# A change to a kernel

A Trainium2 kernel in raw Bass. Each change is traced through the code before it is run; then its result is given, and at the end why.

## The inputs

From the reference program:

~~~python
D_MODEL = 1024
BATCH = 1
SEQ = 256
DEPTH = 2
HEAD_DIM = 64
N_HEADS = D_MODEL // HEAD_DIM
N_HEADS_A = N_HEADS // 2
N_KV_A = N_HEADS_A // 4
N_HEADS_B = N_HEADS - N_HEADS_A
D_FF = 4 * D_MODEL
GRID_W = 64
AXIAL_THETA = 10000.0
ROPE_THETA = 500000.0
ROPE_DIM = HEAD_DIM // 4
BLOCK_Q = 128
DILATED_PATTERNS = ((128, 1), (512, 4), (2048, 16))
NORM_EPS = 1e-6
NEG_INF = -1e30
QA_W = N_HEADS_A * HEAD_DIM
KVA_W = N_KV_A * HEAD_DIM
QB_W = N_HEADS_B * HEAD_DIM
IN_W = QA_W + 2 * KVA_W + 3 * QB_W
MIX_W = QA_W + QB_W
D_MIX = D_MODEL
A_HEADS = (3 * D_MIX) // (8 * HEAD_DIM)
A_WIDTH = A_HEADS * HEAD_DIM
IDX_HEADS = 4
IDX_DIM = HEAD_DIM
DSA_TOPK_MAX = 256
B_HEADS = D_MIX // (4 * HEAD_DIM)
B_QK_DIM = HEAD_DIM // 2
B_WIDTH = B_HEADS * HEAD_DIM
SUBLN_EPS = 1e-5
C_HEADS = A_HEADS
C_WIDTH = C_HEADS * HEAD_DIM
MOBA_BLOCK = 256
MOBA_TOPK = 3
ROPE_FRACTION = 4
MAX_POS_OFFSET = 1024
Q_BLOCK = 128
MOBA_Q_BLOCK = 32
D_FF_2 = 2816
N_EXPERTS = 8
TOP_K_EXPERTS = 2
def setup_inputs(seed=0):
    out = dict(first_inputs(seed))
    for name, value in second_inputs(seed + 1).items():
        if name != "x":
            out[name + "_2"] = value
    return out
def setup_inputs(seed=0):
    import zlib
    import numpy as np
    out = dict(_drawn_inputs(seed))
    spreads = {}
    factors = {'q_norm': 4.516,
     'k_norm': 4.526,
     'out_norm_a': 2.868,
     'out_norm_b': 3.338,
     'diff_lambda_2': 8.0,
     'diff_subln_2': 8.0,
     'b_ada_2': 2.916,
     'g_attn_2': 8.0,
     'g_ffn_2': 7.713,
     'g_final_2': 5.496}
    for name, (base, spread) in spreads.items():
        noise = np.random.default_rng([zlib.crc32(name.encode()), seed]).standard_normal(out[name].shape)
        drawn = base * np.exp(spread * noise) if base else spread * noise
        out[name] = __import__('jax').numpy.asarray(drawn.astype(out[name].dtype))
    for name, factor in factors.items():
        out[name] = (out[name] * factor).astype(out[name].dtype)
    return out
~~~

## The kernel

This version passes the check below. Parts that the changes do not touch are left out, as marked.

~~~python
from contextlib import ExitStack
import itertools
import numpy as np
import concourse.bass as bass
from concourse import mybir
F32 = mybir.dt.float32
F32R = mybir.dt.float32r
I32 = mybir.dt.int32
ALU = mybir.AluOpType
ACT = mybir.ActivationFunctionType
AX = mybir.AxisListType
P = 128
D = 1024
SEQ = 256
TT = SEQ // P
KC = D // P
DEPTH = 2
# ... lines 18 to 45 left out
TILE = 2048
RAW = 4
# ... lines 48 to 52 left out
COL = 512
PIECE = 2048
NPIECE = ADA // PIECE
# ... lines 56 to 64 left out
CONST_W = _n
G_NORM1, G_NORM2, G_OUT, G_ATTN, G_FFN, G_C = 0, 16, 32, 48, 64, 80
NG = 88
S_RAW = RAW * TILE
# ... lines 69 to 75 left out
SCRATCH = 8192
X_LAM, X_ANG, X_WR, X_POS, X_LAMS = 512, 1024, 1280, 1408, 1424
C_RT = TT * IN2
def constants():
    f = np.float32
    out = np.zeros((P, CONST_W), f)
# ... lines 82 to 115 left out
class Tiles:
    def __init__(self, pooled):
        self.t, self.i, self.start, self.at = 0, 0, 0, 0
# ... lines 119 to 122 left out
    def stage(self, raw=RAW, split=SPLIT):
        self.last = {(self.i - 1 - k) % self.split: self.t - 1 - k for k in range(min(self.split, self.i - self.at))}
        self.i, self.raw, self.split, self.start, self.at = 0, raw, split, self.t, 0
    def mark(self):
        self.start = self.t
    def before_split(self):
        if not self.looping and self.i - self.at < self.split:
            return self.last.get(self.i % self.split)
        return self.t - self.split
    def before_raw(self):
        return self.t - self.raw if self.looping or self.i - self.at >= self.raw else None
# ... lines 134 to 156 left out
def build(nc, A, out):
    ctx = ExitStack()
    with ctx:
        def sb(name, shape, dt=F32):
            return ctx.enter_context(nc.sbuf_tensor(name, shape, dt))
        def sem(name):
            return ctx.enter_context(nc.semaphore(name))
# ... lines 164 to 168 left out
        slab = sb("slab", [P, S_RAW + SCRATCH])
# ... lines 170 to 173 left out
        const = sb("const", [P, CONST_W])
# ... lines 175 to 184 left out
        wr_hi = sb("wr_hi", [P, KC, NE], F32R)
        wr_lo = sb("wr_lo", [P, KC, NE], F32R)
        stat = sb("stat", [P, 3, 28])
        att = sb("att", [P, 4, 20, TT])
        half = sb("half", [P, 1])
        flag = sb("flag", [1, 1], I32)
        def k_(name, *shape):
            o, w = _at[name]
            a = const[:, o:o + w]
            if len(shape) == 2:
                a = a.rearrange("p (a b) -> p a b", a=shape[0])
            return a
        ident, ones, before, iota = k_("ident"), k_("ones"), k_("before"), k_("iota")
        def scr(o, n, *shape):
            a = slab[:, S_RAW + o:S_RAW + o + n]
            if len(shape) == 2:
                a = a.rearrange("p (a b) -> p a b", a=shape[0])
            if len(shape) == 3:
                a = a.rearrange("p (a b c) -> p a b c", a=shape[0], b=shape[1])
            return a
        def raw(s):
            return slab[:, s * TILE:(s + 1) * TILE]
        csilu = sb("csilu", [P, KC])
        lam = scr(X_LAM, DEPTH * 4 * 32, DEPTH, 4 * 32)
        ang = scr(X_ANG, 4 * TT * 12, 4, TT * 12)
        posf = scr(X_POS, TT)
        lgT = slab[0:NE, S_RAW + X_YE:S_RAW + X_YE + SEQ]
        lams = scr(X_LAMS, 4 * DEPTH)
        wr = scr(X_WR, KC * NE, KC, NE)
        rt = big[:, C_RT:C_RT + 14 * TT * NE].rearrange("p (i t e) -> p i t e", i=14, t=TT)
        prj = big[:, 0:TT * IN2].rearrange("p (t n) -> p t n", t=TT)
        htf = scr(X_HTF, KC * SEQ, KC, SEQ)
        qkT = scr(X_QKT, 17 * SEQ, 17, SEQ)
        bank = [ctx.enter_context(nc.psum_tensor(f"bank{i}", [P, COL], F32)) for i in range(8)]
        gates = nc.dram_tensor("gates", (DEPTH, P, 2, D), F32, kind="Internal").ap()
        w_loaded = [sem(f"w_loaded{i}") for i in range(6)]
        hi_done, lo_dve, lo_pool = sem("hi_done"), sem("lo_dve"), sem("lo_pool")
        w_used = sem("w_used")
        c_in, r_in, v_in = sem("c_in"), sem("r_in"), sem("v_in")
        x_in = sem("x_in")
        row_in, row_used = sem("row_in"), sem("row_used")
        gc_t, gc_d = sem("gc_t"), sem("gc_d")
        sin_a, sin_d, sin_h = sem("sin_a"), sem("sin_d"), sem("sin_h")
        lam_s, lam_e = sem("lam_s"), sem("lam_e")
        half_d = sem("half_d")
        ss_done, ms_done, rstd_done, xn_done = sem("ss_done"), sem("ms_done"), sem("rstd_done"), sem("xn_done")
        tp_done, tpe_done, hh_done, hl_done = sem("tp_done"), sem("tpe_done"), sem("hh_done"), sem("hl_done")
        pge_done, ksq_done = sem("pge_done"), sem("ksq_done")
        xu_done, xp_done = sem("xu_done"), sem("xp_done")
        tab_done = sem("tab_done")
        rope_b_done, rope_q_done, rope_k_done = sem("rope_b_done"), sem("rope_q_done"), sem("rope_k_done")
        rope_i_done, rope_c_done, rope_a_done = sem("rope_i_done"), sem("rope_c_done"), sem("rope_a_done")
        qt_done, qte_done = sem("qt_done"), sem("qte_done")
        sc_done, mx_done, ex_done, nrm_done = sem("sc_done"), sem("mx_done"), sem("ex_done"), sem("nrm_done")
        pta_t, pta_done, ptb_t, ptb_done = sem("pta_t"), sem("pta_done"), sem("ptb_t"), sem("ptb_done")
        av_done, ysq_done, yh_done, yl_done = sem("av_done"), sem("ysq_done"), sem("yh_done"), sem("yl_done")
        ys_done = sem("ys_done")
        yd_copied, yd_normed, yd_t, ydh_done, ydl_done = (sem("yd_copied"), sem("yd_normed"), sem("yd_t"), sem("ydh_done"),
                                                          sem("ydl_done"))
        ix_done, ixe_done = sem("ix_done"), sem("ixe_done")
        dve_chain = sem("dve_chain")
        act_done, sq_done = sem("act_done"), sem("sq_done")
        ht_done, hidh_done, hidl_done = sem("ht_done"), sem("hidh_done"), sem("hidl_done")
        ada_in = [sem(f"ada_in{i}") for i in range(NPIECE)]
        ada_used, ada_t, ada_e, gate_out = sem("ada_used"), sem("ada_t"), sem("ada_e"), sem("gate_out")
        lg_done, rex_done, sel_done, cnt_done = sem("lg_done"), sem("rex_done"), sem("sel_done"), sem("cnt_done")
        g_done, gt_t, gt_e, ga_done = sem("g_done"), sem("gt_t"), sem("gt_e"), sem("ga_done")
        gf_done, gh_done, gl_done = sem("gf_done"), sem("gh_done"), sem("gl_done")
        ye_done, st_done, ma_done = sem("ye_done"), sem("st_done"), sem("ma_done")
        moved = sem("moved")
        acc_zero, lgt_done, lge_done = sem("acc_zero"), sem("lgt_done"), sem("lge_done")
        flag_done, out_done = sem("flag_done"), sem("out_done")
        LAYERS = range(2 * DEPTH)
        BLOCK1, BLOCK2 = range(DEPTH), range(DEPTH, 2 * DEPTH)
        IN_TILES1 = ([(c, COL, 4 * a, 4) for c in (QB1, KB1, QA1) for a in range(2)] + [(KA1, 2 * P, 0, KC)]
                     + [(VB1, COL, 4 * a, 4) for a in range(2)])
# ... lines 261 to 264 left out
        def in_tiles(l):
            return IN_TILES1 if l < DEPTH else IN_TILES2
        def tiles_in(l):
            return len(in_tiles(l))
# ... lines 269 to 281 left out
        def width_of(l, k):
            return in_tiles(l)[k][1] * in_tiles(l)[k][3] if k < tiles_in(l) else TILE
# ... lines 284 to 335 left out
        FA, FB, SC, OB = (4, 5), (6, 7), (0, 1, 2), 3
# ... lines 337 to 346 left out
        def w_in_of(l):
            return (A["w_in"] if l < DEPTH else A["w_in_2"])[l % DEPTH].rearrange("(k p) n -> p k n", p=P)
        def w_out_of(l):
            return (A["w_out"] if l < DEPTH else A["w_out_2"])[l % DEPTH].rearrange("(k p) n -> p k n", p=P)
# ... lines 351 to 368 left out
        def expert_ring(ring, i, p, t0, loads0, ahead=2):
            done = MT * p + ahead
            ring.t, ring.i, ring.raw, ring.split = t0 + i * (2 * MT) + done, done, MORE_RAW, 3
            ring.at = 0 if isinstance(i, int) and i == 0 and p == 0 and t0 == ring.start else -MORE_RAW
            ring.loads = [c + i * (2 * MT // MORE_RAW) + sum(k % MORE_RAW == s for k in range(done))
                          for s, c in enumerate(loads0)]
# ... lines 375 to 391 left out
        def gate_mul(dve, at, ntt, src, dst, banks):
            for t in range(ntt):
                dve.wait_ge(act_done, at + t + 1)
                dve.tensor_tensor(scr(dst + t * F_GATED, F_GATED), scr(src + t * F_GATED, F_GATED),
# ... lines 396 to 398 left out
        def _(sp):
            ring = Tiles(POOLED)
            def lo_wait(t):
                if ring.by_pool(t):
                    sp.wait_ge(lo_pool, ring.ranked(t) + 1)
                else:
                    sp.wait_ge(lo_dve, FREE_RAW + ring.ranked(t) + 1)
            def all_lo():
# ... lines 407 to 409 left out
                sp.wait_ge(lo_dve, FREE_RAW + ring.ranked(a) + 1)
                pool_lo(b)
            def pool_lo(t):
                sp.wait_ge(lo_pool, sum(k <= t for k in POOLED))
# ... lines 414 to 416 left out
            def tile(parts):
# ... lines 418 to 421 left out
                for dst, src in parts(raw(s)):
                    sp.dma_start(dst, src).then_inc(w_loaded[s], 16)
            def block_of(w, c, n, k0, nk):
                def parts(r):
                    d = r[:, 0:nk * n].rearrange("p (k n) -> p k n", k=nk)
                    for b in range(2):
                        o = b * nk // 2
                        yield d[:, o:o + nk // 2, :], w[:, k0 + o:k0 + o + nk // 2, bass.ds(c, n)]
                tile(parts)
            def cols(w, c, n):
                for a in range(2):
                    block_of(w, c, n, 4 * a, 4)
            def gated(wg, wu, c):
                for a in range(2):
                    def parts(r, a=a):
                        d = r.rearrange("p (k b n) -> p k b n", k=4, b=2)
                        for b, w in enumerate((wg, wu)):
                            yield d[:, :, b, :], w[:, 4 * a:4 * a + 4, bass.ds(c, F_GATED)]
                    tile(parts)
            def rows(w, r0, n):
                for b in range(n):
                    def parts(r, b=b):
                        d = r.rearrange("p (i n) -> p i n", i=2)
                        for i in (1, 0):
                            yield d[:, i:i + 1, :], w[:, bass.ds(r0 + 2 * b + i, 1), :]
                    tile(parts)
            def ada_piece(l, k, n):
                to = scr(X_ADA + n * PIECE, PIECE)
                at = NPIECE * (9 * l + k) + n
                if not isinstance(at, int) or at >= NPIECE:
                    sp.wait_ge(ada_used, at - NPIECE + 1)
                if isinstance(k, int) and k == KC:
                    sp.dma_start(to[0:1, :], A["b_ada_2"][l:l + 1, n * PIECE:(n + 1) * PIECE]).then_inc(ada_in[n], 16)
                else:
                    src = A["w_ada_2"][l].rearrange("(k p) n -> p k n", p=P)
                    sp.dma_start(to.unsqueeze(1), src[:, bass.ds(k, 1), n * PIECE:(n + 1) * PIECE]).then_inc(ada_in[n], 16)
            def row(src, n):
                if n:
# ... lines 460 to 480 stand in the diff
                    row(gates[m, :, 0, :], nrow)
                    nrow += 1
                for c, a in OUT_TILES:
                    block_of(w_out_of(l), c * COL, COL, 4 * a, 4)
                if l < DEPTH:
                    w1 = A["w_mlp_in"][l].rearrange("(k p) n -> p k n", p=P)
                    w2 = A["w_mlp_out"][l].rearrange("(r p) n -> p r n", p=P)
                    J = steps(l)
                    ring.mark()
                    cols(w1, 0, F_UP)
                    sp.wait_ge(av_done, UNIT0[l] + UNITS[l])
                    for n in range(NPIECE):
                        ada_piece(l, 0, n)
                    pool_lo(FF0[l] + 1)
                    with sp.Fori(0, J - 1) as j:
                        ring.enter(j, 4)
                        cols(w1, j * F_UP + F_UP, F_UP)
                        ada_piece(l, j + 1, 0)
                        rows(w2, j * 4, 1)
                        ada_piece(l, j + 1, 1)
                        rows(w2, j * 4 + 2, 1)
                        ada_piece(l, j + 1, 2)
                    ring.leave(J - 1)
                    rows(w2, 4 * (J - 1), 2)
                    for n in range(NPIECE):
                        ada_piece(l, KC, n)
                    if l == DEPTH - 1:
                        sp.wait_ge(rope_k_done, DEPTH)
                        row(A["final_norm"].rearrange("(a n) -> a n", a=1).broadcast_to([P, D]), nrow)
                        nrow += 1
                elif l < MOE:
                    wg = A["w_ff_gate_2"][0].rearrange("(k p) n -> p k n", p=P)
                    wu = A["w_ff_up_2"][0].rearrange("(k p) n -> p k n", p=P)
                    wd = A["w_ff_down_2"][0].rearrange("(r p) n -> p r n", p=P)
# ... lines 515 to 518 left out
                    with sp.Fori(0, J - 1) as j:
# ... lines 520 to 527 left out
                else:
                    stage(MORE_RAW)
                    def expert_loads(t0, loads0, n0):
                        def weights(e):
                            return [A[n][0, bass.ds(e, 1)].rearrange("a (k p) n -> p (a k) n", p=P)
                                    for n in ("w_exp_gate_2", "w_exp_up_2", "w_exp_down_2")]
                        def body(i, p, n, first, last):
                            wg, wu, wd = weights(2 * i + p)
                            expert_ring(ring, i, p, t0, loads0)
                            def step(j, norm=False):
                                gated(wg, wu, j * F_GATED + F_GATED)
                                if norm:
                                    sp.wait_ge(sc_done, 2 * (UNIT0[l] + UNITS[l]))
# ... lines 541 to 549 left out
                            expert_steps(sp, ring, lambda j: final(j) if isinstance(j, int) else step(j))
                        ring.t, ring.i, ring.loads = t0, 0, list(loads0)
                        ring.at = 0 if t0 == ring.start else -MORE_RAW
                        gated(*weights(0)[:2], 0)
                        each_expert(sp, n0, body)
# ... lines 555 to 557 left out
                    sp.wait_ge(flag_done, 1)
                    full = sp.value_load(flag[0:1, 0:1], min_val=0, max_val=SEQ)
                    with sp.If(full > P):
                        expert_loads(*expert_after(t0, loads0), NE)
            row(A["g_final_2"].rearrange("(a n) -> a n", a=1).broadcast_to([P, D]), nrow)
            for t in range(TT):
                sp.wait_ge(xn_done, NORMED + t + 1)
                sp.dma_start(out[0, t * P:(t + 1) * P, :], h[:, t, :]).then_inc(out_done, 16)
            sp.wait_ge(out_done, 16 * TT)
        @block.gpsimd
        def _(pool):
            roots = [0]
            def root(o, n):
                roots[0] += 1
                pool.wait_ge(ms_done, roots[0])
                pool.tensor_tensor(stat[:, 2, o:o + n], stat[:, 1, o:o + n], half[:, 0:1].broadcast_to([P, n]), ALU.pow).then_inc(rstd_done, 1)
            def norm_roots():
                for t in range(TT):
                    roots[0] += 1
                    pool.wait_ge(ms_done, roots[0])
                    pool.tensor_tensor(stat[:, 2, t:t + 1], stat[:, 1, t:t + 1], half[:, 0:1], ALU.pow).then_inc(rstd_done, 1)
            for l in range(DEPTH):
                pool.dma_start(qkg[:, l, 0, :], A["q_norm"][l:l + 1, :].broadcast_to([P, HD])).then_inc(v_in, 16)
                pool.dma_start(qkg[:, l, 1, :], A["k_norm"][l:l + 1, :].broadcast_to([P, HD])).then_inc(v_in, 16)
                pool.dma_start(subg[:, l, :], A["diff_subln_2"][l:l + 1, :].broadcast_to([P, HD])).then_inc(v_in, 16)
                pool.dma_start(lam[:, l, :], A["diff_lambda_2"][l:l + 1].rearrange("a b c -> a (b c)").broadcast_to([P, 4 * 32])
                             ).then_inc(v_in, 16)
            with nc.allow_non_contiguous_dma(reason="256 positions"):
                pool.dma_start(posi[:, :].unsqueeze(2), A["positions_2"].rearrange("a (t p) -> p t a", p=P)).then_inc(v_in, 16)
            pool.dma_start(wr[:, :, :], A["w_router_2"][0].rearrange("(k p) e -> p k e", p=P)).then_inc(v_in, 16)
            def lo(t, q, n=TILE):
                pool.wait_ge(hi_done, t + 1)
                for b in range(4):
                    o = slice(b * n // 4, (b + 1) * n // 4)
                    ins = pool.tensor_tensor(w_lo[:, q, o], raw(q)[:, o], w_hi[:, q, o].bitcast(F32), ALU.subtract)
                ins.then_inc(lo_pool, 1)
            def lo_of(l, *ks):
                for k in ks:
                    lo(TILE0[l] + k, (SLOT0[l] + k) % RAW, width_of(l, k))
            def ff_lo(l):
                for k in range(2):
                    q = (SLOT0[l] + tiles_in(l) + len(OUT_TILES) + k) % RAW if l < DEPTH else k
# ... lines 600 to 606 stand in the diff
                for i in range(2):
                    g = qkg[:, l, i, :]
                    pool.tensor_tensor(g_tables[:, 2 * i], cos, g.unsqueeze(1).broadcast_to([P, TT, HD]), ALU.mult)
                    for t in range(TT):
                        gb = g.rearrange("p (b d) -> p b d", b=2)
                        sb_ = sin[:, t, :].rearrange("p (b d) -> p b d", b=2)
                        to = g_tables[:, 2 * i + 1, t].rearrange("p (b d) -> p b d", b=2)
                        for o, w in ((0, 16), (16, 0)):
                            ins = pool.tensor_tensor(to[:, :, o:o + 16], sb_[:, :, o:o + 16], gb[:, :, w:w + 16], ALU.mult)
                ins.then_inc(tab_done, 1)
            pool.wait_ge(half_d, 1)
            for l in LAYERS:
                if l == 0:
                    norm_roots()
                if l != DEPTH:
                    lo_of(l, 0, 1)
                if l:
                    norm_roots()
                if l < DEPTH:
                    gain_tables(l)
                    lo_of(l, 6, 7, 8)
                    root(8, HA * TT)
                    root(24, KVA * TT)
                    lo_of(l, 9, 10, 11, 12)
                    root(2, TT)
                    ff_lo(l)
                    root(4, TT)
                else:
                    lo_of(l, 5, 6, 7, 8, 9, 10, 11, 12, 13, 14)
                    root(8, TT * B2)
                    lo_of(l, 15, 16)
                    if l == MOE:
                        pool.wait_ge(av_done, UNIT0[l] + UNITS[l])
                        pool.memset(big[:, 0:TT * D], 0.0).then_inc(acc_zero, 1)
# ... lines 641 to 656 left out
        def _(dve):
# ... lines 658 to 692 left out
            def turn(gain, shift):
                m = turned[0]
                turned[0] += 1
                for k in range(KC):
                    src = bank[k // 2][:, (k % 2) * SEQ:(k % 2 + 1) * SEQ]
                    dve.wait_ge(tp_done, KC * m + k - k % 2 + 2)
                    if shift is None:
                        dve.tensor_scalar(htf[:, k, :], src, gain(k), None, ALU.mult).then_inc(tpe_done, 1)
                    else:
                        dve.tensor_scalar(htf[:, k, :], src, gain(k), shift(k), ALU.mult, ALU.add).then_inc(tpe_done, 1)
                for b in range(2):
                    ks = slice(4 * b, 4 * b + 4)
                    dve.wait_ge(hh_done, 2 * m + b + 1)
                    dve.tensor_tensor(hT_lo[:, ks, :], htf[:, ks, :], hT_hi[:, ks, :].bitcast(F32), ALU.subtract
                                      ).then_inc(hl_done, 1)
            def gain_of(at):
                return lambda k: gcol[:, at + k:at + k + 1]
            def gated_gain(l, which):
                return lambda k: modg[:, l, which, k:k + 1]
            def shift_of(l, v):
                return lambda k: modcol[:, l, KC * v + k:KC * v + k + 1]
            def x_update(c, gated_, src, wait):
                wait()
                for t in range(TT):
                    at = x[:, t, c * COL:(c + 1) * COL]
                    if gated_:
                        tmp = scr(X_SP + t * COL, COL)
                        link(dve.tensor_tensor(tmp, src(t), rowg[:, c * COL:(c + 1) * COL], ALU.mult))
                        ins = dve.tensor_tensor(at, tmp, at, ALU.add)
                    else:
                        ins = dve.tensor_tensor(at, src(t), at, ALU.add)
                    if c == D // COL - 1:
                        updated(ins)
            def updated(ins):
                updates[0] += 1
                ins.then_inc(xu_done, 1)
            mark(dve.memset(half[:, :], -0.5))
            dve.memset(stat[:, :, :], 0.0).then_inc(lo_dve, FREE_RAW)
            dve.memset(ang[:, :, :], 0.0).then_inc(w_used, FREE_SPLIT)
            dve.wait_ge(lo_dve, FREE_RAW)
            dve.wait_ge(w_used, FREE_SPLIT)
            dve.wait_ge(dve_chain, 1)
            dve.nop().then_inc(half_d, 1)
            dve.nop().then_inc(pge_done, FREE_BANKS)
            dve.wait_ge(gc_t, 1)
            dve.tensor_copy(gcol[:, :], bank[7][:, 0:NG]).then_inc(gc_d, 1)
# ... lines 739 to 745 stand in the diff
                dve.wait_ge(dve_chain, n_chain[0])
                big_f = 12582912.0
                link(dve.tensor_scalar(ang[:, 1], ang[:, 0], float(1 / (2 * np.pi)), None, ALU.mult))
                link(dve.tensor_scalar(ang[:, 1], ang[:, 1], big_f, None, ALU.add))
                link(dve.tensor_scalar(ang[:, 1], ang[:, 1], big_f, None, ALU.subtract))
                p1 = 6.28125
                p2 = float(np.float32(round((2 * np.pi - p1) * 2 ** 21) / 2 ** 21))
                p3 = float(2 * np.pi - p1 - p2)
                for part in (p1, p2, p3):
                    link(dve.scalar_tensor_tensor(ang[:, 0], ang[:, 1], -part, ang[:, 0], ALU.mult, ALU.add))
                pi = float(np.float32(3.1415925))
                link(dve.tensor_scalar(ang[:, 0], ang[:, 0], pi, -pi, ALU.min, ALU.max))
                dve.tensor_scalar(ang[:, 1], ang[:, 0], 0.5, None, ALU.mult).then_inc(sin_a, 1)
                dve.wait_ge(sin_h, 2)
                link(dve.tensor_tensor(ang[:, 3], ang[:, 3], ang[:, 3], ALU.mult))
                link(dve.tensor_scalar(ang[:, 3], ang[:, 3], -2.0, 1.0, ALU.mult, ALU.add))
                for tab, o, n in ((rope64, 0, 8), (rope32, 8, 4)):
                    for t in range(TT):
                        a = 12 * t + o
                        mark(dve.tensor_copy(tab[:, 0, t, 0:n], ang[:, 3, a:a + n]))
                        mark(dve.tensor_copy(tab[:, 0, t, n:2 * n], ang[:, 3, a:a + n]))
                        mark(dve.tensor_scalar(tab[:, 1, t, 0:n], ang[:, 2, a:a + n], -1.0, None, ALU.mult))
                        mark(dve.tensor_copy(tab[:, 1, t, n:2 * n], ang[:, 2, a:a + n]))
                dve.wait_ge(dve_chain, n_chain[0])
                dve.nop().then_inc(sin_d, 1)
                for l in range(DEPTH):
                    v = lam[:, l, :].rearrange("p (a b n) -> p a b n", a=2, b=2)
                    link(dve.tensor_tensor(v[:, :, 0, :], v[:, :, 0, :], v[:, :, 1, :], ALU.mult))
                    r = dve.tensor_reduce(lams[:, 2 * l:2 * l + 2], v[:, :, 0, :], AX.X, ALU.add)
                    r.then_inc(lam_s, 1)
                dve.wait_ge(lam_e, 1)
                for l in range(DEPTH):
                    start = 0.8 - 0.6 * float(np.exp(-0.3 * l))
                    link(dve.tensor_tensor(nlam[:, l:l + 1], lams[:, 5 + 2 * l:6 + 2 * l], lams[:, 4 + 2 * l:5 + 2 * l], ALU.subtract))
# ... lines 780 to 800 left out
            def heads_of(src, heads, d):
                return prj[:, :, src:src + heads * d].rearrange("p t (h d) -> p t h d", h=heads)
# ... lines 803 to 805 left out
            for l in LAYERS:
# ... lines 807 to 809 left out
                if l == DEPTH:
                    dve.wait_ge(ada_e, 5 * DEPTH)
                    for d in range(DEPTH):
                        for which, v, at in ((0, 1, G_ATTN), (1, 3, G_FFN)):
                            mark(dve.scalar_tensor_tensor(modg[:, d, which, :], modcol[:, d, KC * v:KC * v + KC], 1.0,
                                                          gcol[:, at + KC * d:at + KC * d + KC], ALU.add, ALU.mult))
                    settle()
                if l < DEPTH:
                    turn(gain_of(G_NORM1 + KC * m), None)
# ... lines 819 to 826 left out
                def masked_max(u):
                    for s in range(2):
# ... lines 829 to 834 left out
                        for t in range(TT):
                            to = sp_set(s, u)[:, t]
                            src = bank[SC[j % 3]][:, t * SEQ:(t + 1) * SEQ]
                            least = att[:, 1, j, t:t + 1]
                            if l < DEPTH and u >= B1:
                                a = 2 * (u - B1) + s
                                dve.tensor_scalar(to, src, nrq[:, a, t:t + 1], -TAKEN, ALU.mult, ALU.min, accum_out=least
                                                  ).then_inc(mx_done, 1)
                            else:
# ... lines 844 to 849 left out
                                dve.tensor_tensor_reduce(to, src, mask[:, t], -SCALE32 if is_diff(l, u) else -SCALE, -TAKEN,
# ... lines 851 to 871 left out
                def y_low(u):
                    k, half_ = y_chunk(l, u), bank[OB][:, (u % 2) * SEQ:(u % 2 + 1) * SEQ]
                    dve.wait_ge(yh_done, pairs_before(l, u) + 1)
                    if l < DEPTH:
                        hi_, lo_ = (hid_hi, hid_lo) if u < B1 else (hT_hi, hT_lo)
                        dve.scalar_tensor_tensor(lo_[:, k % 4, :], half_, gcol[:, G_OUT + KC * m + k:G_OUT + KC * m + k + 1],
# ... lines 878 to 880 left out
                if l < DEPTH:
# ... lines 882 to 893 left out
                    def axial_parts(src, heads, i, tmp):
                        v, w = heads_of(src, heads, HD), tmp.rearrange("p t (h d) -> p t h d", h=heads)
# ... lines 896 to 938 left out
                    def add_part(c, banks, o, used, last):
                        dve.wait_ge(w_used, FREE_SPLIT + T0 + tiles_in(l) + used + 1)
                        for t in range(TT):
                            at = x[:, t, c * COL:(c + 1) * COL]
                            ins = dve.scalar_tensor_tensor(at, bank[banks[t]][:, :], stat[:, 2, o + t:o + t + 1], at, ALU.mult, ALU.add)
# ... lines 944 to 971 left out
                else:
                    def doubled(src, o, signal):
                        link(dve.tensor_copy(h[:, :, o:o + HD], prj[:, :, src:src + HD]))
                        dve.tensor_copy(h[:, :, o + HD:o + 2 * HD], prj[:, :, src:src + HD]).then_inc(signal, 1)
# ... lines 976 to 1034 left out
                    def diff_low():
                        dve.wait_ge(ydh_done, m + 1)
                        src = bank[4][:, :].rearrange("p (k n) -> p k n", k=2)
                        dve.tensor_tensor(hT_lo[:, 3:5, :], src, hT_hi[:, 3:5, :].bitcast(F32), ALU.subtract).then_inc(ydl_done, 1)
# ... lines 1039 to 1083 left out
                if l < DEPTH:
                    turn(gain_of(G_NORM2 + KC * m), None)
                else:
                    turn(gated_gain(m, 1), shift_of(m, 2))
                def hid_lo_part(at, t, n, b):
                    dve.wait_ge(hidh_done, at + t + 1)
                    src = b[:, 0:n * P].rearrange("p (f n) -> p f n", f=n)
                    o = slice(t * P, (t + 1) * P)
                    dve.tensor_tensor(hid_lo[:, 0:n, o], src, hid_hi[:, 0:n, o].bitcast(F32), ALU.subtract
                                      ).then_inc(hidl_done, 1)
                if l < DEPTH:
                    def ada(k, n):
# ... lines 1096 to 1098 left out
                        at = 9 * l + k
                        dve.wait_ge(ada_in[n], 16 * (at + 1))
                        if isinstance(k, int) and k == 0:
                            ins = dve.tensor_scalar(acc, w, c, None, ALU.mult)
                        else:
                            dve.wait_ge(ada_used, NPIECE * (at - 1) + n + 1)
# ... lines 1105 to 1226 left out
                def add_output(n):
                    dve.wait_ge(st_done, n + 1)
                    for t in range(TT):
                        for c in range(2):
                            at = acc[:, t, c * COL:(c + 1) * COL]
                            dve.wait_ge(ma_done, 4 * n + 1)
                            dve.tensor_tensor(at, bank[4 + 2 * t + c][:, :], at, ALU.add).then_inc(ma_done, 1)
# ... lines 1234 to 1255 left out
                    each_expert(dve, n0, body)
                    add_output(n0 + NE - 1)
                loads0 = [0] * MORE_RAW
                experts(t0, loads0, 0)
                full = dve.value_load(flag[0:1, 0:1], min_val=0, max_val=SEQ)
                dve.wait_ge(ma_done, 1 + 4 * NE)
                with dve.If(full > P):
                    dve.tensor_scalar(pos, pos, -float(P), None, ALU.add).then_inc(moved, 1)
                    dve.wait_ge(moved, 1)
                    expert_ring(ring, NE // 2, 0, t0, loads0, 0)
                    lo()
                    lo()
                    experts(t0 + NE * MT, loads0, NE)
                    dve.wait_ge(ma_done, 1 + 8 * NE)
                rows_used[0] += 1
                dve.wait_ge(row_in, 16 * rows_used[0])
                for t in range(TT):
                    ins = dve.tensor_tensor(acc[:, t, :], acc[:, t, :], rowg[:, :], ALU.mult)
                    link(ins)
                    if t == TT - 1:
                        dve.nop().then_inc(row_used, 1)
                    updated(dve.tensor_tensor(x[:, t, :], acc[:, t, :], x[:, t, :], ALU.add))
            rows_used[0] += 1
            dve.wait_ge(row_in, 16 * rows_used[0])
            norm(h)
        @block.scalar
        def _(act):
            ring = Tiles(POOLED)
            def hi(n=TILE):
                prev = ring.before_split()
                t, s, q, k = ring.next()
                act.wait_ge(w_loaded[s], 32 * k)
                if prev is not None:
                    act.wait_ge(w_used, FREE_SPLIT + prev + 1)
                act.activation(w_hi[:, q, 0:n], raw(s)[:, 0:n], ACT.Copy).then_inc(hi_done, 1)
# ... lines 1291 to 1296 stand in the diff
                    act.wait_ge(x_in, 16)
                    act.wait_ge(lo_dve, FREE_RAW)
                for t in range(TT):
                    if updates[0]:
                        act.wait_ge(xu_done, TT * (updates[0] - 1) + t + 1)
                    act.activation(h[:, t, :], x[:, t, :], ACT.Square, accum_out=stat[:, 0, t:t + 1]).then_inc(ss_done, 1)
                updates[0] += 1
            turned = [0]
            def turn():
                m = turned[0]
                turned[0] += 1
                for b in range(2):
                    ks = slice(4 * b, 4 * b + 4)
                    act.wait_ge(tpe_done, KC * m + 4 * (b + 1))
                    act.activation(hT_hi[:, ks, :], htf[:, ks, :], ACT.Copy).then_inc(hh_done, 1)
            def ada_columns(l):
                act.wait_ge(ada_t, 5 * l + 1)
                act.activation(modcol[:, l, :], bank[0][:, 0:4 * KC], ACT.Copy).then_inc(ada_e, 1)
            def ada_gates(l):
                for i, b in enumerate(GATE_BANKS[l]):
                    act.wait_ge(ada_t, 5 * l + 2 + i)
                    act.activation(scr(X_ADA + i * COL, COL), bank[b][:, :], ACT.Copy).then_inc(ada_e, 1)
                act.wait_ge(ada_e, 5 * (l + 1))
                act.dma_start(gates[l].rearrange("p a n -> p (a n)"), scr(X_ADA, 2 * D)).then_inc(gate_out, 16)
            def tables():
                act.wait_ge(gc_d, 1)
                act.activation(csilu[:, :], gcol[:, G_C:G_C + KC], ACT.Silu)
                act.wait_ge(sin_a, 1)
                act.activation(ang[:, 2], ang[:, 0], ACT.Sin).then_inc(sin_h, 1)
                act.activation(ang[:, 3], ang[:, 1], ACT.Sin).then_inc(sin_h, 1)
                act.wait_ge(lam_s, DEPTH)
                act.activation(lams[:, 4:8], lams[:, 0:4], ACT.Exp).then_inc(lam_e, 1)
            ub = 0
            for l in LAYERS:
                m = l % DEPTH
# ... lines 1332 to 1353 left out
                def turned_out(*bs):
                    for b in bs:
                        w, k = len(turn_of(l, b)), turn_chunk(l, b)
                        act.wait_ge(qt_done, Q0 + b + 1)
                        src = bank[(TURN_BANK1 if l < DEPTH else TURN_BANK2)[b]][:, 0:w * SEQ].rearrange("p (a n) -> p a n", a=w)
                        act.activation(qkT[:, k:k + w, :], src, ACT.Copy).then_inc(qte_done, 1)
# ... lines 1360 to 1371 left out
                def y_high(u):
                    k, half_ = y_chunk(l, u), bank[OB][:, (u % 2) * SEQ:(u % 2 + 1) * SEQ]
                    act.wait_ge(av_done, U0 + u + 1)
                    if l < DEPTH:
                        act.activation(y_square(u), half_, ACT.Square).then_inc(ysq_done, 1)
                        to = hid_hi if u < B1 else hT_hi
                        act.activation(to[:, k % 4, :], half_, ACT.Copy, scale=gcol[:, G_OUT + KC * m + k:G_OUT + KC * m + k + 1]
# ... lines 1379 to 1466 left out
                def hid_high_part(at, t, n, b):
                    act.wait_ge(ht_done, at + t + 1)
                    src = b[:, 0:n * P].rearrange("p (f n) -> p f n", f=n)
                    act.activation(hid_hi[:, 0:n, t * P:(t + 1) * P], src, ACT.Copy).then_inc(hidh_done, 1)
# ... lines 1471 to 1566 left out
        def _(pe):
# ... lines 1568 to 1595 left out
            def rows_of(dst, left, n, k0, nk, first, last, ntt=TT):
                q = next_low()
                for k in range(nk):
                    s = slice(k * n, (k + 1) * n)
                    for t in range(ntt):
                        ins = product(dst[t][:, 0:n], *left(k0 + k, t), w_hi[:, q, s], w_lo[:, q, s],
                                      first and k == 0, last and k == nk - 1)
# ... lines 1603 to 1608 left out
            def down(at, nd, ntt, dst, first, last):
                pe.wait_ge(hidl_done, at + ntt)
# ... lines 1611 to 1621 left out
            def turn_hidden(at, ntt, n, src, width_, dst):
                for t in range(ntt):
                    pe.wait_ge(sq_done, at + t + 1)
                    for f in range(n):
                        ins = pe.transpose(dst[t][:, f * P:(f + 1) * P],
                                           scr(src + t * width_ + f * P, P), ident)
                    ins.then_inc(ht_done, 1)
            pe.wait_ge(c_in, 16)
            pe.wait_ge(r_in, 16 * R_LOADS)
            pe.transpose(bank[7][:, 0:NG], slab[0:NG, S_RAW:S_RAW + P], ident[0:NG, 0:NG]).then_inc(gc_t, 1)
            def gate_rows(l, banks):
                for i, b in enumerate(banks):
# ... lines 1634 to 1638 left out
            for l in LAYERS:
# ... lines 1640 to 1650 left out
                def in_tile(i, to, waits_rows=False):
                    c, n, k0, nk = in_tiles(l)[i]
                    if waits_rows:
                        pe.wait_ge(hl_done, 2 * (turned[0] - 1) + 1 + k0 // 4)
                    rows_of(banks_of(to), lhs, n, k0, nk, k0 == 0, k0 + nk == KC)
                def turn_heads(b):
                    to = (TURN_BANK1 if l < DEPTH else TURN_BANK2)[b]
                    for i, (where, c) in enumerate(turn_of(l, b)):
                        for t in range(TT):
                            src = prj[:, t, c:c + P] if where == "prj" else h[:, t, c:c + P]
                            o = i * SEQ + t * P
                            ins = pe.transpose(bank[to][:, o:o + P], src, ident)
# ... lines 1663 to 1665 left out
                def scores(u):
# ... lines 1667 to 1669 left out
                    for t in range(TT):
                        for s, (base, dims) in enumerate(bases(l, u)):
# ... lines 1672 to 1676 left out
                def turn_scores(u):
                    n0 = 4 * (U0 + u)
                    for s in range(1 if is_diff(l, u) else 2):
                        if s == 0:
                            pe.wait_ge(nrm_done, n0 + (4 if is_diff(l, u) else 2))
                            pe.wait_ge(pta_done, U0 + u)
                        else:
                            pe.wait_ge(nrm_done, n0 + 4)
                            pe.wait_ge(ptb_done, pairs_before(l, u))
                        for k in range(TT):
                            for t in range(TT):
                                o = k * SEQ + t * P
                                ins = pe.transpose(bank[PT[s]][:, o:o + P], sp_set(s, u)[:, t, k * P:(k + 1) * P], ident)
                        ins.then_inc(ptb_t if s else pta_t, 1)
                def values(u):
                    pe.wait_ge(pta_done, U0 + u + 1)
                    vc = v_columns(l, u)
                    if is_diff(l, u):
                        for t in range(TT):
                            for k in range(TT):
                                ins = pe.matmul(bank[OB][:, t * SEQ + HD * u:t * SEQ + HD * (u + 1)],
                                                pt_set(0)[:, k * SEQ + t * P:k * SEQ + (t + 1) * P], prj[:, k, vc[0]:vc[0] + HD],
                                                start=k == 0, stop=k == TT - 1)
                    else:
                        n = pairs_before(l, u)
                        pe.wait_ge(ptb_done, n + 1)
                        if n > PAIR0[l]:
                            pe.wait_ge(yl_done, n)
                        elif l >= DEPTH:
                            pe.wait_ge(yd_copied, m + 1)
                        for k in range(TT):
                            for s in range(2):
                                ins = pe.matmul(bank[OB][HD * s:HD * (s + 1), (u % 2) * SEQ:(u % 2 + 1) * SEQ],
                                                prj[:, k, vc[s]:vc[s] + HD], pt_set(s)[:, k * SEQ:(k + 1) * SEQ],
                                                start=k == 0, stop=k == TT - 1)
# ... lines 1712 to 1717 stand in the diff
                                            start=i == 0, stop=i == 3)
                    ins.then_inc(ys_done, 1)
                def out_tile(i, to, first, last):
                    a = OUT_TILES[i][1]
                    def left(k, t):
                        if l < DEPTH and a:
                            s = slice(t * P, (t + 1) * P)
                            return hid_hi[:, k - 4, s], hid_lo[:, k - 4, s]
                        return lhs(k, t)
                    rows_of(banks_of(to), left, COL, 4 * a, 4, first, last)
                in_tile(0, FA, True)
                in_tile(1, FA, True)
                in_tile(2, FB)
                in_tile(3, FB)
                if l < DEPTH:
                    pe.wait_ge(pge_done, evacuated + TT)
                    in_tile(4, FA)
                    pe.wait_ge(rope_b_done, l + 1)
                    for b in range(4):
                        turn_heads(b)
                    in_tile(5, FA)
                    for n in range(NU + 2):
                        if n < B1:
                            chunks_in((2, 3, 4, 4)[n])
                        if n == B1:
                            chunks_in(TURNS1)
                        if n < NU:
                            scores(n)
                        if 0 <= n - 1 < NU:
                            if n == 1:
                                pe.wait_ge(ksq_done, 2 * TT * (l + 1))
                            turn_scores(n - 1)
                        if n >= 2:
                            if n == 2:
                                pe.wait_ge(pge_done, evacuated + 5 * TT)
# ... lines 1753 to 1861 left out
                if l < MOE:
# ... lines 1863 to 1878 left out
                    if l < DEPTH:
                        pe.wait_ge(ada_used, NPIECE * 9 * (l + 1))
                        pe.wait_ge(act_done, ub)
                        for i, v in enumerate(COLUMN_VECTORS):
# ... lines 1883 to 1972 left out
_INS = ["x", "norm1", "w_in", "q_norm", "k_norm", "out_norm_a", "out_norm_b", "w_out", "norm2", "w_mlp_in",
        "w_mlp_out", "final_norm", "c_2", "positions_2", "w_in_2", "w_out_2", "diff_lambda_2", "diff_subln_2",
        "w_ada_2", "b_ada_2", "g_attn_2", "g_ffn_2", "w_ff_gate_2", "w_ff_up_2", "w_ff_down_2", "w_router_2",
        "w_exp_gate_2", "w_exp_up_2", "w_exp_down_2", "g_final_2"]
def kernel(**inputs):
# ... lines 1978 to 1982 left out
    A = {n[3:]: nc.dram_tensor(n, a.shape, mybir.dt.from_np(a.dtype), kind="ExternalInput").ap()
         for n, a in arrays.items()}
    out = nc.dram_tensor("out_0", (1, SEQ, D), F32, kind="ExternalOutput").ap()
    build(nc, A, out)
    r = _run(nc, [arrays], core_ids=[0])
    return r.results[0]["out_0"]
~~~

## The check

Each version is built for the chip and then run in the instruction-level simulator with its race detector on. The run must end, and the outputs must be finite and agree with the reference within bounds. A version can fail by a data race, a semaphore race, a deadlock, NaN or inf, wrong values, a read of memory that it has not written, or a refusal by the build. The simulator fills memory that was never written with NaN and refuses most reads of bytes that still belong to an earlier tile.

## Change 1, to the kernel above

~~~diff
--- before.py
+++ after.py
@@ -460,21 +460,14 @@
                     sp.wait_ge(row_used, n)
                 sp.dma_start(rowg[:, :], src).then_inc(row_in, 16)
             sp.dma_start(x[:, :, :], A["x"][0].rearrange("(t p) d -> p t d", p=P)).then_inc(x_in, 16)
-            sp.dma_start(const[:, :], A["consts"]).then_inc(c_in, 16)
-            g = slab[:, S_RAW:S_RAW + P]
-            for at, src in ((G_NORM1, A["norm1"]), (G_NORM2, A["norm2"]), (G_ATTN, A["g_attn_2"]),
-                            (G_FFN, A["g_ffn_2"])):
-                sp.dma_start(g[at:at + 16, :], src.rearrange("l (k n) -> (l k) n", n=P)).then_inc(r_in, 16)
-            for l in range(DEPTH):
-                for i, src in enumerate((A["out_norm_a"], A["out_norm_b"])):
-                    at = G_OUT + KC * l + 4 * i
-                    sp.dma_start(g[at:at + 4, :], src[l].rearrange("(k n) -> k n", n=P)).then_inc(r_in, 16)
-            sp.dma_start(g[G_C:G_C + KC, :], A["c_2"][0].rearrange("(k n) -> k n", n=P)).then_inc(r_in, 16)
+            sp.dma_start(const[:, 0:P], A["consts"][:, 0:P]).then_inc(c_in, 16)
             nrow = 0
             for l in LAYERS:
                 m = l % DEPTH
-                for c, n, k0, nk in in_tiles(l):
+                for i, (c, n, k0, nk) in enumerate(in_tiles(l)):
                     block_of(w_in_of(l), c, n, k0, nk)
+                    if l == 0 and i == 1:
+                        sp.dma_start(const[:, P:CONST_W], A["consts"][:, P:CONST_W]).then_inc(c_in, 16)
                 if l >= DEPTH:
                     if l == DEPTH:
                         sp.wait_ge(gate_out, 16 * DEPTH)
@@ -600,7 +593,7 @@
                     lo(FF0[l] + k, q)
             def gain_tables(l):
                 pool.wait_ge(v_in, 16 * V_LOADS)
-                pool.wait_ge(c_in, 16)
+                pool.wait_ge(c_in, 32)
                 if l:
                     pool.wait_ge(rope_k_done, l)
                 cos, sin = k_("ax_cos", TT, HD), k_("ax_sin", TT, HD)
@@ -739,7 +732,7 @@
             def tables():
                 dve.wait_ge(v_in, 16 * V_LOADS)
                 link(dve.tensor_copy(posf[:, :], posi[:, :]))
-                dve.wait_ge(c_in, 16)
+                dve.wait_ge(c_in, 32)
                 inv = const[:, _at["inv64"][0]:_at["inv64"][0] + 12]
                 for t in range(TT):
                     mark(dve.tensor_scalar(ang[:, 0, 12 * t:12 * t + 12], inv, posf[:, t:t + 1], None, ALU.mult))
@@ -1291,6 +1284,15 @@
             def hi_of(l, *ks):
                 for k in ks:
                     hi(width_of(l, k))
+            g = slab[:, S_RAW:S_RAW + P]
+            for at, src in ((G_NORM1, A["norm1"]), (G_NORM2, A["norm2"]), (G_ATTN, A["g_attn_2"]),
+                            (G_FFN, A["g_ffn_2"])):
+                act.dma_start(g[at:at + 16, :], src.rearrange("l (k n) -> (l k) n", n=P)).then_inc(r_in, 16)
+            for l in range(DEPTH):
+                for i, src in enumerate((A["out_norm_a"], A["out_norm_b"])):
+                    at = G_OUT + KC * l + 4 * i
+                    act.dma_start(g[at:at + 4, :], src[l].rearrange("(k n) -> k n", n=P)).then_inc(r_in, 16)
+            act.dma_start(g[G_C:G_C + KC, :], A["c_2"][0].rearrange("(k n) -> k n", n=P)).then_inc(r_in, 16)
             updates = [0]
             def squares():
                 if not updates[0]:
@@ -1712,6 +1714,7 @@
                     ins.then_inc(av_done, 1)
                 def squares_sum(u0, to):
                     pe.wait_ge(ysq_done, PAIR0[l] + u0 + 4)
+                    pe.wait_ge(c_in, 32)
                     for t in range(TT):
                         for i in range(4):
                             ins = pe.matmul(bank[to][:, t:t + 1], y_square(u0 + i)[:, t * P:(t + 1) * P], ones[:, 0:1],
~~~

### Trace

1. The diff, hunk by hunk.
 - SP: the single `const[:, :]` load becomes `const[:, 0:P]`, adding 16 to `c_in`. The nine gain-row loads on `r_in` leave SP. Inside the l == 0 loop, after i == 1, a load of `const[:, P:CONST_W]` adds another 16 to `c_in`.
 - Pool, `gain_tables`: the wait on `c_in` goes from 16 to 32.
 - DVE, `tables`: the same, 16 to 32.
 - ACT: the nine gain-row loads into `slab[:, S_RAW:S_RAW + P]` are issued here, on `r_in`.
 - PE, `squares_sum`: gains `pe.wait_ge(c_in, 32)`.
 - Not touched: `pe.wait_ge(c_in, 16)` at the head of PE, before the first `pe.transpose`.

2. The moved gain rows. Do they still total `16 * R_LOADS`? The loads are norm1, norm2, g_attn_2 and g_ffn_2 (4), out_norm_a and out_norm_b for two layers (4), and c_2 (1). That makes 9 before and 9 after, each adding 16, so 144 either way. `R_LOADS` stands in unprinted lines, but the count has not changed. `pe.wait_ge(r_in, 16 * R_LOADS)` needs every increment of all nine loads, so it cannot be met by a mixture. The rows cover 0–15, 16–31, 48–63, 64–79, 32–35, 36–39, 40–43, 44–47 and 80–87. They are disjoint and fill rows 0..87, and the transpose reads `slab[0:NG, ...]` with NG = 88. This closes.

3. Is an ACT-issued DMA legal here, and does anything on ACT hold it up? The Trainium skill (DMA: Bandwidth & Descriptors) lets SP and ACT both issue plain copies. ACT already issues one in `ada_gates`. The new DMAs have no wait in front of them in the printed lines. They stand among the function definitions, before the layer loop and before `squares` is called, so ACT issues them at the start. They cannot be held by a wait that depends on PE. No cycle forms through `gc_t`, `gc_d` and ACT's `tables`, because the loads precede all of these.

4. Can another writer meet the g bytes? They occupy scratch offsets 0..127. The printed early scratch users are `lam` at 512, `ang` at 1024, `wr` at 1280, `posf` at 1408 and `lams` at 1424, all clear of 0..127. Later users such as `htf` have an offset in unprinted lines. `turn` writes `htf` on DVE only after `dve.wait_ge(gc_t, 1)` earlier in the same stream, and the `gc_t` transpose follows the full `r_in` wait. The bytes are landed and read by then.

5. The const column split. Which readers use columns 0:P and which use the rest? The column layout `_at` is not printed. `ident` must be 128 wide, and the split evidently takes it as first; that line is left out. The readers past P in printed lines are these. DVE `inv` follows `dve.wait_ge(c_in, 32)`. Pool `cos` and `sin` follow `pool.wait_ge(c_in, 32)`. PE `ones[:, 0:1]` follows the new 32 wait in `squares_sum`. Later DVE readers of other constants have 32 behind them if `tables` is called ahead of them on the same queue. The two halves `[0, P)` and `[P, CONST_W)` write disjoint columns and cover the whole tensor. No gap shows.

6. Does a wait for 32 mean that both halves landed? The only increments of `c_in` are 16 + 16, so 32 needs all of them. Pool, DVE and the new PE wait are sound. The second load is issued after two tiles, at i == 1. Two tiles use raw slots 0 and 1 of RAW = 4, and `before_raw` returns None for `self.i - self.at` below 4. The printed part therefore demands no release for those tiles. No consumer needing 32 blocks SP on the way to the second load. No deadlock appears.

7. Now the wait that stayed at 16. PE executes:
 `pe.wait_ge(c_in, 16)`
 `pe.wait_ge(r_in, 16 * R_LOADS)`
 `pe.transpose(bank[7][:, 0:NG], slab[...], ident[0:NG, 0:NG])`.
 Question: can `c_in` reach 16 with part of `const[:, 0:P]` still outstanding? Before the change `c_in` had one load with 16 increments, so 16 meant complete. Now there are two loads. The wait is exact only if the second load is issued after the first is known complete.

8. Testing that ordering. SP's printed order is: x load; const load 1 (+16); tile 0 with two DMAs on `w_loaded[0]`; tile 1 with two DMAs on `w_loaded[1]`; const load 2 (+16). No `sp.wait_ge` on `c_in` stands between. The conditions in `tile` are partly unprinted, but for tiles 0 and 1 `before_raw()` returns None, so no earlier tile has to be released. Nothing PE does after its `c_in` wait is required either. Four weight DMAs separate the two const loads on the queue, but that is issue order only.

9. Does queue order protect the count? The Trainium skill (DMA: Bandwidth & Descriptors) says that completion is not FIFO per issuing engine. It also says that when two DMAs in flight share one semaphore, a wait can pass early because the later DMA's engine completions fill the count. Both const loads have 128 partitions as the slowest dim, so k = 16 and each SDMA engine posts +1. Example: engines 0–14 finish load 1 (15), engine 0 also finishes load 2 (16), and engine 15 still owes load 1. The value is 16 while the partitions of engine 15 lack `ident`. The strongly ordered write only orders increments within one engine, so this mix is not excluded.

10. Could the second wait on PE hide this? `r_in` counts loads issued from ACT into a different buffer and has no relation to `c_in`. It adds delay but no ordering. The transpose reads `ident` rows 0..87, and in the 128-partition swizzle engine 15 writes 92–95 and 124–127. For engine 0 or 8 as the laggard, rows 0–3 or 64–67 are affected, inside the 88 read. The missing bytes are therefore really among those read, and later transposes use all of `ident`.

11. Compare other shared semaphores in printed code. `w_loaded[s]` has two loads per tile and is waited at `32 * k`, the full sum. `v_in` and `r_in` wait for their totals, and `gate_out` for `16 * DEPTH`. `row_in` is paced by `row_used`, and `ada_in[n]` by `ada_used`. Each has either a total or a pacing wait. The `c_in` value of 16 is the one intermediate threshold with an unpaced second load.

12. The added PE wait in `squares_sum` stands before the matmuls and after the `ysq_done` wait. It is met early in the run and repeats harmlessly at later layers, because `c_in` is never reset in printed lines.

13. Ranking. No deadlock, capacity problem or operand error shows. The gain-row move is sound. The fault is PE's unchanged `wait_ge(c_in, 16)`, which increments of either const load can meet. It stands at the head of PE, before any output exists. The typical timing would probably still give right values, since the small load goes first, so the expected symptom is a report on the semaphore rather than wrong numbers. The remaining doubt is whether the detector credits two loads on one SP queue with ordered increments, which the skill does not grant. The forecast is a semaphore race on `c_in`.

Verdict before the run: it fails with a semaphore race (chance of passing: 20 in 100).

### Result

The version failed with a semaphore race.

~~~text
SemaphoreRace: PE (I-7817) waits for semaphore $110 c_in >= 16, which can be met by SP (I-53) (incremented it to 16) and also by SP (I-58) (incremented it to 32): on hardware the wait may pass after either.
~~~

## Trying a fix

Steps 7 to 9 found this fault. I-7817 is PE's unchanged `pe.wait_ge(c_in, 16)`; I-53, reaching 16, is SP's `const[:, 0:P]` load, and I-58, reaching 32, its `const[:, P:CONST_W]` load. SP must see 16 before issuing I-58; the waits for 32 can then stay.

~~~diff
--- before.py
+++ after.py
@@ -468,4 +468,5 @@
                     block_of(w_in_of(l), c, n, k0, nk)
                     if l == 0 and i == 1:
+                        sp.wait_ge(c_in, 16)
                         sp.dma_start(const[:, P:CONST_W], A["consts"][:, P:CONST_W]).then_inc(c_in, 16)
                 if l >= DEPTH:
~~~

SP issues the second const load only after all 16 increments of the first, so every increment of I-58 is ordered after those that PE counts. The first load needs nothing from later SP work, so the wait adds no cycle, and the totals of 16 and 32 stay. It takes no new semaphore. The remaining risk is a reader past column P, in lines left out, that never waits for 32. Chance of passing: 88 in 100.

The patched version passed the check.

The run confirms that one SP wait for 16 before the second load satisfies the check; the patched version was not run on a chip. It cures the fault and keeps the split and the ACT loads. It gives up overlap: the second load and later SP work wait for the first. "SP must see 16" is too strong, since a semaphore for the second load alone would also separate the counts. No printed place needs the same mending.

## Why change 1 failed

The deciding rule is the message's, and the Trainium skill's DMA page states the same hazard: two DMAs in flight sharing one semaphore can pass a wait before the earlier one has landed. Before the change a single load gave `c_in` its only 16, so the same wait meant that all of `const` had landed.

By that page a chip could be harmed too: `pe.transpose` could read `ident` before it landed. No chip run shows it.

The trace in hindsight. Steps 7 to 9 decided it, and they hold.

Step 5 rested on left-out lines: the layout `_at`, that `ident` fills columns 0 to 127, and where DVE's `tables` is called. Step 8 rested partly on the unprinted body of `tile`. The patched version keeps the same column split and the same readers, which supports step 5 for the simulator.

The failing run settles step 13's doubt: the checker does not treat two loads on one SP queue as ordered increments. Step 3's moved gain loads also stand in the patched version, with no fault reported.

To carry over. When one DMA load is split in two on the same semaphore, recheck every wait, including unchanged ones: a wait for the first load alone is safe if the second load's increments are ordered after that wait or after all the increments that it counts. Otherwise raise the wait to the new total, where that closes no cycle, or give the second load its own semaphore.
